# A change to a kernel

A Trainium2 kernel in raw Bass. Each change is traced through the code before it is run; then its result is given, and at the end why.

## The inputs

From the reference program:

~~~python
D_MODEL = 1024
BATCH = 1
SEQ = 512
DEPTH = 1
MEM_LEN = 256
RMS_EPS = 1e-6
SB_HEADS = 16
SB_HEAD_DIM = 64
SB_WIDTH = SB_HEADS * SB_HEAD_DIM
SB_BLOCK = 128
SSM_EXPAND = 2
SSM_INNER = SSM_EXPAND * D_MODEL
SSM_HEAD_DIM = 64
SSM_HEADS = SSM_INNER // SSM_HEAD_DIM
SSM_GROUPS = 4
SSM_STATE = 128
SSM_CONV = 4
SSM_CHUNK = 128
SSM_CONV_DIM = SSM_INNER + 2 * SSM_GROUPS * SSM_STATE
XA_HEADS = 4
XA_HEAD_DIM = D_MODEL // XA_HEADS
FFN_HIDDEN = ((8 * D_MODEL + 767) // 768) * 256
IN_SIZES = (SB_WIDTH, SB_WIDTH, SB_WIDTH, SSM_INNER, SSM_CONV_DIM, SSM_HEADS, D_MODEL, D_MODEL)
IN_WIDTH = 3 * SB_WIDTH + SSM_INNER + SSM_CONV_DIM + SSM_HEADS + 2 * D_MODEL
D_MIX = D_MODEL
ATT_HEADS = 8
ATT_KV_HEADS = 2
ATT_HEAD_DIM = 64
WINDOW = 128
ATT_BLOCK = 128
GLA_HEADS = 4
GLA_DK = 64
GLA_DV = 128
GLA_GATE_RANK = 16
GLA_TAU = 16.0
GLA_CHUNK = 64
PEER_HEADS = 8
PEER_QDIM = 256
N_KEYS = 128
N_EXPERTS = N_KEYS * N_KEYS
PEER_TOPK = 16
PEER_BLOCK = 128
NORM_EPS = 1e-6
def setup_inputs(seed=0):
    out = dict(first_inputs(seed))
    for name, value in second_inputs(seed + 1).items():
        if name != "x":
            out[name + "_2"] = value
    return out
def setup_inputs(seed=0):
    import zlib
    import numpy as np
    out = dict(_drawn_inputs(seed))
    spreads = {}
    factors = {'conv_b': 6.051,
     'g_ssm_norm': 4.271,
     'g_post_mix': 3.417,
     'g_pre_xa': 4.412,
     'g_mem': 2.973,
     'g_post_xa': 4.338,
     'g_pre_ffn': 4.05,
     'g_post_ffn': 5.765,
     'b_ada_2': 7.166,
     'norm1_w_2': 8.0,
     'attn_sinks_2': 35.856,
     'gla_gate_up_2': 2.737,
     'gla_gate_bias_2': 8.0,
     'gla_norm_w_2': 8.0,
     'norm2_w_2': 8.0,
     'peer_wq_2': 7.557,
     'peer_subkeys_2': 7.551,
     'peer_u_2': 8.0,
     'peer_v_2': 7.494,
     'final_norm_w_2': 7.352}
    for name, (base, spread) in spreads.items():
        noise = np.random.default_rng([zlib.crc32(name.encode()), seed]).standard_normal(out[name].shape)
        drawn = base * np.exp(spread * noise) if base else spread * noise
        out[name] = __import__('jax').numpy.asarray(drawn.astype(out[name].dtype))
    for name, factor in factors.items():
        out[name] = (out[name] * factor).astype(out[name].dtype)
    return out
~~~

## The kernel

This version passes the check below. Parts that the changes do not touch are left out, as marked.

~~~python
import numpy as np
import concourse.bass as bass
from concourse import mybir
F32 = mybir.dt.float32
F32R = mybir.dt.float32r
U32 = mybir.dt.uint32
ACT = mybir.ActivationFunctionType
ALU = mybir.AluOpType
AX = mybir.AxisListType.X
P = 128
D = 1024
T = 512
NT = T // P
KD = D // P
MEM = 256
# ... lines 16 to 53 left out
C_IOTA = C_SWA + 2 * P
C_END = C_IOTA + P
def constant_matrices():
    r = np.arange(P)[:, None]
    c = np.arange(P)[None, :]
    parts = [r == c, -(r >= c).astype(np.float32), -np.ones((P, P)), r <= c, r > c, np.ones((P, P))]
    for level in range(LEVELS):
        half = 1 << level
        parts.append((r // (2 * half) == c // (2 * half)) & (r % (2 * half) < half) & (c % (2 * half) >= half))
    parts.append(np.where(c > r, 0.0, -1e30))
    parts.append(np.where(c <= r, 0.0, -1e30))
    parts.append(np.broadcast_to(np.arange(P), (P, P)))
    return np.concatenate([np.asarray(x, np.float32) for x in parts], axis=1)
V_PRE, V_MEM, V_XA, V_FFN, V_N1, V_N2, V_C = (KD * i for i in range(7))
V_SSM = 7 * KD
V_CB = V_SSM + 16
V_CW = V_CB + 24
V_BADA = V_CW + 96
V_GLAN = V_BADA + 48
# ... lines 73 to 78 stand in the diff
        view = w.rearrange("(k p) n -> p k n", p=P)
        first = len(chunks)
        for k0 in range(0, ktiles, WK):
            kn = min(WK, ktiles - k0)
            chunks.append((len(groups), k0, kn, [(view[:, k0:k0 + kn, c0:c1], dst, c1 - c0) for c0, c1, dst in segments]))
        groups.append((name, first, len(chunks) - 1, jobs, evac))
    def plain(name, w, c0, n, ktiles=KD, jobs=4, evac="av"):
        for i in range(n):
            group(f"{name}{i}", w, [(c0 + 512 * i, c0 + 512 * i + 512, 0)], ktiles, jobs, evac)
    def vector_chunks(w, i):
        view = w.rearrange("(k p) n -> p k n", p=P)
        for k0 in range(0, KD, WK):
            chunks.append((None, k0, WK, [(view[:, k0:k0 + WK, 512 * i:512 * i + 512], 0, 512)]))
    w_in, w_in2 = a["w_in"], a["w_in_2"]
    plain("q", w_in, OFF_Q, 2)
    plain("k", w_in, OFF_K, 2)
    plain("v", w_in, OFF_V, 2)
    plain("br", a["w_br_att"], 0, 2)
    plain("ga", w_in, OFF_GA, 2, evac="a")
    plain("xbc", w_in, OFF_XBC, 6, evac="a")
    group("dt", w_in, [(OFF_DT, OFF_DT + P, 0)], jobs=1, evac="a")
    plain("z", w_in, OFF_Z, 4, evac="a")
    plain("gs", w_in, OFF_GS, 2, evac="a")
    plain("bs", a["w_br_ssm"], 0, 2, 16, evac="v")
    plain("mix", a["w_mix_out"], 0, 2, evac="v")
    plain("xk", a["w_xkv"], 0, 2)
    plain("xv", a["w_xkv"], 1024, 2)
    plain("xq", a["w_xq"], 0, 2)
# ... lines 107 to 114 stand in the diff
    group("in2", w_in2, [(OFF2_GK, OFF2_GK + 256, 0), (OFF2_AK + 64, OFF2_AK + 128, 256), (OFF2_AK, OFF2_AK + 64, 320),
                         (OFF2_GLR, OFF2_GLR + 16, 384)])
    group("in3", w_in2, [(OFF2_GG, OFF2_GG + 512, 0)], evac="a")
    group("in4", w_in2, [(OFF2_GV, OFF2_GV + 512, 0)])
    plain("out", a["w_out_2"], 0, 2, evac="v")
    plain("pq", a["peer_wq_2"], 0, 4, evac="a")
    return groups, chunks
def build_program(nc, a, out):
    from contextlib import ExitStack
    GROUPS, CHUNKS = weight_stream(a)
    G = {name: g for g, (name, *_) in enumerate(GROUPS)}
    acc_before = [sum(x[3] for x in GROUPS[:g]) for g in range(len(GROUPS) + 1)]
    act_evacs = [sum("a" in x[4] for x in GROUPS[:g]) for g in range(len(GROUPS) + 1)]
    dve_evacs = [sum("v" in x[4] for x in GROUPS[:g]) for g in range(len(GROUPS) + 1)]
    last_of_group = {x[2]: g for g, x in enumerate(GROUPS)}
    landed_count = [16 * sum(len(CHUNKS[m][3]) for m in range(n % WSLOTS, n + 1, WSLOTS)) for n in range(len(CHUNKS))]
    plain = [c[0] is not None for c in CHUNKS]
    open_chunks_before = [sum(plain[m] and m not in last_of_group for m in range(n)) for n in range(len(CHUNKS) + 1)]
    plain_before = [sum(plain[:n]) for n in range(len(CHUNKS) + 1)]
# ... lines 134 to 139 left out
    with ExitStack() as ctx:
        def sem(name):
            return ctx.enter_context(nc.semaphore(name))
        CONST = 16512
# ... lines 144 to 150 left out
        A = M + 16 * KB
        TT = A + 48 * KB
# ... lines 153 to 155 left out
        vec = at("vec", CONST, 8, [P, V_END])
# ... lines 157 to 172 left out
        smx = stat[:, 64:72]
# ... lines 174 to 229 left out
        mem_n = at("mem_n", TT, 16, [P, 2, D])
        mhi = at("mhi", A, 32, [P, KD, MEM], F32R)
        mlo = at("mlo", A, 40, [P, KD, MEM], F32R)
        kx = at("kx", A, 16, [P, KD, MEM])
        vx = at("vx", A, 24, [P, 2, D])
        qx = at("qx", A, 32, [P, KD, T])
        px = at("px", TT, 16, [P, 2, 4, MEM])
        ptx = at("ptx", TT, 0, [P, 8, T])
# ... lines 238 to 324 left out
        ps = ctx.enter_context(nc.psum_tensor("ps", [P, 8, 512], F32))
        def b4(bank, n=4):
            return ps[:, bank, :].rearrange("p (n c) -> p n c", n=n)
# ... lines 328 to 364 left out
        S = {}
        def s(name):
            if name not in S:
                S[name] = sem(name)
            return S[name]
        def row_count(b, k):
            r = 16 * b + k
            return r % RING, r // RING + 1
        def tile_count(m):
            return m % STREAM, stream_base[m % STREAM] + 16 * (m // STREAM + 1)
        def block_of(kind, t, h):
            return BLOCKS.index((kind, t, h))
        def top_done(t, h):
            return TOP_ORDER.index((t, h)) + 1
        def used(eng, n):
            if n in last_of_group:
                eng.wait_ge(acc_ready, acc_before[last_of_group[n] + 1])
            else:
                eng.wait_ge(w_used, open_chunks_before[n + 1])
        def go_of(c, h):
            return ps[:, 2 * (c // 2) + h % 2, 256 * (c % 2) + P * (h // 2):256 * (c % 2) + P * (h // 2) + P]
        def bank_of(first, k):
            return (4 * (G[first] % 2) + k) % 8
        def part_count(r, half, i):
# ... lines 389 to 394 stand in the diff
            x_tiles = a["x"][0].rearrange("(i p) d -> p i d", p=P)
            for i in range(0, NT, 2):
                sp.dma_start(x_res[:, i:i + 2, :], x_tiles[:, i:i + 2, :]).then_inc(x_landed[i // 2], 16)
            sp.dma_start(cst[:], a["cst"]).then_inc(consts_landed, 16)
            sp.dma_start(vec[:], a["vec"]).then_inc(consts_landed, 16)
            sp.dma_start(row[:, 0:R_END], a["row"].broadcast_to((P, R_END))).then_inc(consts_landed, 16)
            for n in range(NCHUNK):
                _, _, kn, segments = CHUNKS[n]
                if n >= WSLOTS:
                    if plain[n - WSLOTS]:
                        sp.wait_ge(w_lo, plain_before[n - WSLOTS + 1])
                    else:
                        sp.wait_ge(s("vector_used"), vector_before[n - WSLOTS + 1])
                for src, dst, width in segments:
                    sp.dma_start(wraw[:, n % WSLOTS, 0:kn, dst:dst + width], src).then_inc(landed[n % WSLOTS], 16)
            sp.wait_ge(tr_ready, KD * 5)
            for m in range(2 * NKEYS):
                if m < STREAM:
                    sp.wait_ge(w_hi, plain_before[max(range(m, NCHUNK, WSLOTS)) + 1])
# ... lines 414 to 433 left out
        def scalar_program(act):
            steps = [0]
            rounded = [0]
            def link(ins):
                steps[0] += 1
                ins.then_inc(act_step, 1)
                act.wait_ge(act_step, steps[0])
            def round_upto(n_last):
                while rounded[0] <= min(n_last, NCHUNK - 1):
# ... lines 443 to 450 left out
                    act.activation(whi[:, n % WSLOTS, 0:kn, :], wraw[:, n % WSLOTS, 0:kn, :], ACT.Copy).then_inc(w_hi, 1)
            def group(g, jobs, evac):
                round_upto(ahead(GROUPS[g][2]))
                for j in jobs:
                    acc_wait(act, g, j)
                    ins = evac(j, 4 * (g % 2) + j)
                ins.then_inc(act_evac, 1)
            def to_features(dst, base_tile, scale=1.0, n=T):
                return lambda j, bank: act.activation(dst[:, base_tile + j, :], ps[:, bank, 0:n], ACT.Copy, scale=scale)
            def to_tokens(dst, half):
                return lambda j, bank: act.activation(dst[:, j, 512 * half:512 * half + 512], ps[:, bank, :], ACT.Copy)
# ... lines 462 to 498 left out
            def rms_round(r, gain, first):
                for k in range(KD):
                    act.wait_ge(tr_ready, KD * r + k + 1)
                    act.activation(hhi[:, k, :], ps[:, bank_of(first, k), :], ACT.Copy, scale=vec[:, gain + k:gain + k + 1]).then_inc(h_hi, 1)
# ... lines 503 to 511 left out
            for i in range(2):
                group(G[f"q{i}"], (0, 1), to_features(q_t, 4 * i, SB_DIM ** -0.5))
            for i in range(2):
                group(G[f"k{i}"], (0, 1), to_features(k_t, 4 * i))
# ... lines 516 to 518 left out
            def log_part(h):
# ... lines 520 to 526 left out
                link(act.activation(sb_l[:, h % 2, :], sb_l[:, h % 2, :], ACT.Exp, scale=-1.0))
                act.activation(sb_l[:, h % 2, :], sb_l[:, h % 2, :], ACT.Ln, bias=1.0).then_inc(l_ready, 1)
            def weights_part(h):
                zb = 3 * (h % 2)
                act.wait_ge(tail_ready, h + 1)
                act.activation(sb_w[:, h % 2, 0:512], ps[:, zb, :], ACT.Exp)
                act.activation(sb_w[:, h % 2, 512:1024], ps[:, zb + 1, :], ACT.Exp)
                act.activation(sb_w[:, h % 2, 1024:1280], ps[:, zb + 2, 0:256], ACT.Exp).then_inc(w_ready, 1)
            def round_heads(hp):
                act.wait_ge(o_ready, 2 * hp + 2)
                act.activation(ohi[:, hp, :], ps[:, 6 + hp % 2, :], ACT.Copy).then_inc(o_hi, 1)
# ... lines 538 to 545 left out
            for i in range(2):
                group(G[f"br{i}"], (0, 1), to_features(attbr, 4 * i))
            for i in range(2):
                group(G[f"ga{i}"], range(4), lambda j, bank: act.activation(gate_a[:, 4 * i + j, :], ps[:, bank, :], ACT.Sigmoid))
            def silu_tiles(f):
                dst = [xst, xst, xst, xst, b_t, c_t][f]
                for j in range(4):
# ... lines 553 to 555 left out
                    act.activation(dst[:, j, :], cacc[:, j, :], ACT.Silu, bias=vec[:, V_CB + 4 * f + j:V_CB + 4 * f + j + 1]).then_inc(s("xs_ready"), 1)
            def x_tokens(f):
                for j in range(2):
                    act.wait_ge(s("xtr_ready"), 4 * f + j + 1)
                    act.activation(xs[:, :, P * (4 * f + j):P * (4 * f + j + 1)], b4(4 * (G[f"xbc{f}"] % 2) + j), ACT.Copy).then_inc(s("xtok_ready"), 1)
            for f in range(6):
                if f == 0:
                    act.wait_ge(s("merged_done"), 8)
                def copy_raw(j, bank):
                    if f >= 1:
                        act.wait_ge(s("conv_ready"), 4 * f)
                    return act.activation(raw[:, j, 3:515], ps[:, bank, :], ACT.Copy)
# ... lines 568 to 572 left out
                if f == 0:
                    act.activation(csil, vec[:, V_C:V_C + KD], ACT.Silu)
            group(G["dt"], (0,), lambda j, bank: act.activation(dt_t[:, :], ps[:, bank, :], ACT.Copy))
            act.preload_act_table_set("natural_log_exp_and_others")
            act.activation(nega, row[:, R_ALOG:R_ALOG + 32], ACT.Exp).then_inc(s("dt_act"), 1)
            act.wait_ge(s("dt_dve"), 1)
            link(act.activation(dtb[:], dta[:], ACT.Abs))
            link(act.activation(dtb[:], dtb[:], ACT.Exp, scale=-1.0))
            act.activation(dtb[:], dtb[:], ACT.Ln, bias=1.0).then_inc(s("dt_act"), 1)
            act.wait_ge(s("acs_ready"), 1)
            act.activation(eacs[:], b4(5)[:, :, 0:32], ACT.Exp)
            act.activation(ecd[:], b4(5)[:, :, 32:64], ACT.Exp)
            act.activation(dta[:], b4(5)[:, :, 32:64], ACT.Copy).then_inc(s("dt_act"), 1)
            act.wait_ge(s("dt_dve"), 3)
            act.activation(dtb[:], dtb[:], ACT.Exp).then_inc(s("dt_act"), 1)
            act.wait_ge(s("dt_dve"), 4)
            for u in range(16):
# ... lines 590 to 592 left out
                for e in range(8):
                    h = 8 * g + e
                    ins = act.activation(xe[:, u % 2, e, :], xs[:, c, SSM_P * h:SSM_P * h + SSM_P], ACT.Copy, scale=dtw[:, c, h:h + 1])
                ins.then_inc(s("xe_ready"), 1)
                act.wait_ge(s("cb_ready"), u + 1)
                act.activation(btok[:, u % 2, :], ps[:, 4, P:2 * P], ACT.Copy).then_inc(s("btok_ready"), 1)
                act.wait_ge(s("seg_ready"), u + 1)
                act.activation(dec[:, u % 2, 0:4, :], b4(2 * (u % 2)), ACT.Exp)
                act.activation(dec[:, u % 2, 4:8, :], b4(2 * (u % 2) + 1), ACT.Exp).then_inc(s("dec_ready"), 1)
# ... lines 602 to 613 left out
            for n in range(0, 16, 2):
                i, g = n % 4, n // 4
                ysl = xs[:, i, 512 * g:512 * g + 512]
                act.activation(ysl, ysl, ACT.Copy, scale=rstdy[:, n:n + 1]).then_inc(s("ysc_ready"), 1)
            gates_s(1)
            for f in range(16):
                act.wait_ge(s("ytr_ready"), f + 1)
                act.activation(yhi[:, :, P * f:P * f + P], b4((f + 4) % 8), ACT.Copy, scale=vec[:, V_SSM + f:V_SSM + f + 1]).then_inc(s("yhi_ready"), 1)
            for i in range(2):
                round_upto(ahead(GROUPS[G[f"bs{i}"]][2]))
                for k in range(4 * i, 4 * i + 4):
                    act.wait_ge(s("merged_s"), k + 1)
                    act.activation(mix_hi[:, k, :], merged[:, k, :], ACT.Copy).then_inc(o_hi, 1)
            act.dma_start(mem_s[:], a["mem"][0].rearrange("(i p) d -> p i d", p=P)).then_inc(s("vectors_landed"), 16)
            act.wait_ge(s("vectors_landed"), 16)
            for i in range(2):
                if i:
                    act.wait_ge(s("msq_ready"), 1)
                act.activation(mem_n[:, 0, :], mem_s[:, i, :], ACT.Square, accum_out=ssq[:, i:i + 1]).then_inc(s("msq_ready"), 1)
            root(meps[:, 0:2])
            act.dma_start(grow[:], a["g_post_mix"].broadcast_to((P, D))).then_inc(grow_landed, 16)
            act.wait_ge(s("memn_ready"), 2)
            first_parts(1, "mix")
            round_upto(ahead(GROUPS[G["mix1"]][2]))
# ... lines 638 to 653 stand in the diff
            for i in range(2):
                group(G[f"xq{i}"], (0, 1), to_features(qx, 4 * i, XA_DIM ** -0.5))
            for i in range(NT):
                act.wait_ge(s("xmax_ready"), i + 1)
# ... lines 658 to 667 stand in the diff
            act.dma_start(grow[:], a["g_post_xa"].broadcast_to((P, D))).then_inc(grow_landed, 16)
            act.preload_act_table_set("sqrt_and_others")
            first_parts(2, "xo")
            second_parts(2, "xo")
            rms_round(2, V_FFN, "gu0")
            def round_gu(f):
                for j in range(2):
                    act.wait_ge(dve_evac, dve_evacs[G[f"gu{f}"] + 1])
                    act.activation(guhi[:, 2 * f + j, :], gtmp[:, f % 2, j, :], ACT.Copy).then_inc(s("gu_hi"), 1)
            for f in range(11):
                def gate_up(j, bank):
                    if f >= 2:
                        act.wait_ge(s("gu_lo"), 2 * (f - 1))
                    return act.activation(gtmp[:, f % 2, j, :], ps[:, bank, :], ACT.Silu)
                group(G[f"gu{f}"], (0, 1), gate_up)
                round_gu(f)
            act.preload_act_table_set("sqrt_and_others")
            round_upto(ahead(GROUPS[G["dn0"]][2]))
# ... lines 686 to 695 left out
            for k in range(KD):
                act.wait_ge(s("aff_ready"), k + 1)
                act.activation(hhi[:, k, :], haff[:, k, :], ACT.Copy).then_inc(h_hi, 1)
            group(G["in0"], (0, 1), to_features(aq_t, 0, 0.125))
            group(G["in1"], (0, 1), lambda j, bank: act.activation([ak_t, av_t][j][:, :], ps[:, bank, :], ACT.Copy))
            group(G["in2"], (0, 1), to_features(gk_t, 0))
# ... lines 702 to 706 left out
            for t2 in range(2):
                act.activation(neg_la[:, t2, :], ps[:, 4 + t2, :], ACT.Copy, scale=-1.0)
            act.activation(la_t[:, 0, :], ps[:, 4, :], ACT.Abs)
            link(act.activation(la_t[:, 1, :], ps[:, 5, :], ACT.Abs))
            link(act.activation(la_t[:], la_t[:], ACT.Exp, scale=-1.0))
            act.activation(la_t[:], la_t[:], ACT.Ln, bias=1.0).then_inc(s("gla_act"), 1)
            def level_decay(lv):
# ... lines 714 to 716 left out
                act.activation(d[:], d[:], ACT.Exp, scale=-1.0).then_inc(s("gdec_ready"), 1)
            def gla_part(b):
                if b == 0:
                    act.wait_ge(s("bcs_ready"), 8)
                    act.activation(q_in[:], b_cs[:], ACT.Exp).then_inc(s("gla_act"), 1)
                    act.activation(g_dl[:], b_cs[:, :, P - 1::P], ACT.Exp).then_inc(s("gla_act"), 1)
                if b == 1:
                    act.wait_ge(s("bd_ready"), 1)
                    act.activation(k_out[:], k_out[:], ACT.Exp).then_inc(s("gla_act"), 1)
# ... lines 726 to 728 left out
            def sw_exp(b):
# ... lines 730 to 732 left out
                for h in range(SW_HEADS):
                    act.activation(sw[:, h, lo:], sw[:, h, lo:], ACT.Exp, bias=st[:, 8 + h:9 + h], accum_out=st[:, 16 + h:17 + h])
                act.activation(st[:, 24:32], st[:, 24:32], ACT.Exp).then_inc(s("sw_exp"), 1)
            sw_exp(0)
            for b in range(NT):
                if b + 1 < NT:
                    sw_exp(b + 1)
                for n in range(4):
                    if n % 2 == 0:
# ... lines 742 to 745 left out
                        act.activation(sw_pt[:, 4 * n:4 * n + 4, :][:, m, :], b4(4 + n)[:, m, :], ACT.Copy).then_inc(s("sw_pta"), 1)
                act.wait_ge(s("sw_o"), b + 1)
                act.activation(hhi[:, 0:4, P * b:P * b + P], b4(4), ACT.Copy).then_inc(s("sw_ohi"), 1)
                gla_part(b)
            for c in range(NT):
                act.wait_ge(s("ktr_ready"), c + 1)
                act.activation(k_tok[:, c, :], ps[:, 4 + c, 0:256], ACT.Copy).then_inc(s("ktok_ready"), 1)
# ... lines 753 to 763 left out
            for c in range(NT):
                act.wait_ge(s("gotr_ready"), c + 1)
                act.activation(hhi[:, 4:8, P * c:P * c + P], b4(c), ACT.Copy, scale=go_gain).then_inc(s("go_hi"), 1)
# ... lines 767 to 773 left out
            for k in range(KD):
                act.wait_ge(s("aff_ready"), KD + k + 1)
                act.activation(hhi[:, k, :].rearrange("p (a t) -> p a t", a=2), haff2[:, :, k, :], ACT.Copy).then_inc(h_hi, 1)
# ... lines 777 to 779 left out
            def query_tiles(i):
                return lambda j, bank: act.activation(pq_t[:, i % 2, j, :], ps[:, bank, :], ACT.Copy)
            for i in range(4):
                group(G[f"pq{i}"], range(4), query_tiles(i))
                if i == 0:
                    for n in range(2):
                        act.wait_ge(tr_ready, KD * 5 + 2 * n + 1)
                        act.activation(h2_s[:, n, 0:512], ps[:, 4 * (1 - G["pq0"] % 2) + 2 * n, :], ACT.Copy)
                        act.wait_ge(tr_ready, KD * 5 + 2 * n + 2)
                        act.activation(h2_s[:, n, 512:1024], ps[:, 4 * (1 - G["pq0"] % 2) + 2 * n + 1, :], ACT.Copy).then_inc(s("h2_ready"), 1)
# ... lines 790 to 793 left out
                act.activation(sc0[:, 2 * i:2 * i + 2, :, :].rearrange("p a b c -> p (a b c)"), ps[:, b0, :], ACT.Copy).then_inc(s("sc_ready"), 1)
                for t in range(1, NT):
                    ins = act.activation(stg[:, i % 2, t - 1, :], ps[:, b0 + t, :], ACT.Copy)
# ... lines 797 to 799 left out
            def row_gelu(t, h):
                act.wait_ge(s("head_done"), top_done(t, h))
                act.activation(gates_g[:, t, TOPK * h:TOPK * h + TOPK], gates_g[:, t, TOPK * h:TOPK * h + TOPK], ACT.Exp,
# ... lines 803 to 805 left out
            for n in range(NKEYS):
# ... lines 807 to 814 left out
                if n == 112:
                    act.wait_ge(s("head_done"), top_done(3, PEER_HEADS - 1))
                    act.activation(gates_d[:], gates_d[:], ACT.Exp).then_inc(s("gates_exp"), 1)
            act.wait_ge(s("slots_tr"), 1)
            act.activation(slot_t[:].rearrange("p a t -> p (a t)"), ps[:, 2:4, :].rearrange("p a b -> p (a b)")[:, 0:3 * ND], ACT.Copy).then_inc(s("slots_ready"), 1)
            act.wait_ge(s("slots_ready"), 1)
            link(act.activation(slot_n[:], slot_t[:, 0:2, :], ACT.Copy, scale=-1.0))
            for b in range(ND // 4):
# ... lines 823 to 828 left out
                for m in HOT_ACT:
                    c = 4 * b + m
                    ins = act.activation(hot1[:, b % 2, m, :], hot1[:, b % 2, m, :], ACT.Relu, bias=slot_t[:, 0, c:c + 1], scale=slot_n[:, 0, c:c + 1])
# ... lines 832 to 841 left out
        def gpsimd_program(pool):
            rests = [0]
            def rest_upto(n_last):
                while rests[0] <= min(n_last, NCHUNK - 1):
# ... lines 846 to 851 left out
                    pool.tensor_tensor(wlo[:, n % WSLOTS, 0:kn, :], wraw[:, n % WSLOTS, 0:kn, :],
                                       whi[:, n % WSLOTS, 0:kn, :].bitcast(F32), ALU.subtract).then_inc(w_lo, 1)
# ... lines 854 to 900 left out
            after("mix1")
# ... lines 902 to 957 left out
        def tensor_program(pe):
            def transpose(dst, src):
                return pe.transpose(dst, src, ident)
            def evacuated(name):
                g = G[name]
                pe.wait_ge(act_evac, act_evacs[g + 1])
                pe.wait_ge(dve_evac, dve_evacs[g + 1])
# ... lines 965 to 1049 left out
            evacuated("v1")
# ... lines 1051 to 1107 left out
            evacuated("dt")
# ... lines 1109 to 1113 left out
            pe.matmul(b4(5)[:, :, 0:32], cst[:, C_LE:C_LE + P], adt[:], start=True, stop=True)
            pe.matmul(b4(5)[:, :, 32:64], cst[:, C_ONE:C_ONE + P], adt[:], start=True, stop=True).then_inc(s("acs_ready"), 1)
# ... lines 1116 to 1152 left out
            evacuated("gs0")
            for f in range(16):
                if f == 4:
                    evacuated("gs1")
                if f >= 8:
                    pe.wait_ge(s("yhi_ready"), f - 7)
                    pe.wait_ge(s("ylo_ready"), f - 7)
                for i in range(NT):
                    ins = transpose(ps[:, (f + 4) % 8, P * i:P * i + P], xs[:, i, P * f:P * f + P])
                ins.then_inc(s("ytr_ready"), 1)
            def y_halves(n):
                pe.wait_ge(s("yhi_ready"), max(12, 2 * n + 2))
                pe.wait_ge(s("ylo_ready"), max(12, 2 * n + 2))
            def mix_halves(n):
                pe.wait_ge(o_hi, 8 + 2 * n + 2)
                pe.wait_ge(o_lo, 8 + 2 * n + 2)
            for i in range(2):
                features(G[f"bs{i}"], lambda k: yhi[:, :, P * k:P * k + P], lambda k: ylo[:, k, :], before=y_halves)
# ... lines 1171 to 1181 stand in the diff
            for i in range(2):
                g = G[f"xv{i}"]
                def pick(j, slot, kk, k):
                    t, c = slice(P * (j // 2), P * (j // 2) + P), slice(256 * (j % 2), 256 * (j % 2) + 256)
                    return mhi[:, k, t], mlo[:, k, t], whi[:, slot, kk, c], wlo[:, slot, kk, c], ps[:, 4 * (g % 2) + j, 0:256]
                project(g, pick)
            evacuated("xv1")
            transpose_normed(1, "xq0")
            for i in range(2):
# ... lines 1191 to 1213 stand in the diff
            pe.wait_ge(s("pt_dve"), 4)
            for d in range(KD):
                h = d // 2
                for mt in range(2):
                    ins = pe.matmul(ps[:, d, :], vx[:, mt, P * d:P * d + P], ptx[:, 2 * h + mt, :], start=mt == 0, stop=mt == 1)
                ins.then_inc(s("ox_ready"), 1)
            pe.wait_ge(o_hi, 16 + KD)
            pe.wait_ge(o_lo, 16 + KD)
            for i in range(2):
                tokens(G[f"xo{i}"], ohi, olo, tile_by_tile=i == 1)
            transpose_normed(2, "gu0", "xo")
            leads = [0]
            def modulation(bank):
                i = leads[0]
                leads[0] += 1
                pe.wait_ge(s("vector_used"), 4 * (i + 1))
                for c in range(4):
                    ins = pe.matmul(ps[:, bank, 4 * (i // 11) + c:4 * (i // 11) + c + 1], mod_acc[:, i % 2, P * c:P * c + P], cst[:, C_ONE:C_ONE + 1], start=True, stop=True)
# ... lines 1232 to 1247 left out
            evacuated("in3")
# ... lines 1249 to 1255 left out
            evacuated("in4")
# ... lines 1257 to 1359 left out
            def sub_scores(i):
                evacuated(f"pq{i}")
# ... lines 1362 to 1368 left out
            for i in range(4):
# ... lines 1370 to 1374 left out
                if i == 0:
                    evacuated("out1")
# ... lines 1377 to 1413 left out
        def vector_program(v):
            steps = [0]
            def link(ins):
                steps[0] += 1
                ins.then_inc(dve_step, 1)
                v.wait_ge(dve_step, steps[0])
            def col(base, k):
                return vec[:, base + k:base + k + 1]
            def group(g, jobs, evac):
                for j in jobs:
                    acc_wait(v, g, j)
                    ins = evac(j, 4 * (g % 2) + j)
                ins.then_inc(dve_evac, 1)
            def to_features(dst, base_tile, scale=None, n=T):
                def evac(j, bank):
                    if scale is None:
                        return v.tensor_copy(dst[:, base_tile + j, :], ps[:, bank, 0:n])
                    return v.tensor_scalar(dst[:, base_tile + j, :], ps[:, bank, 0:n], scale, None, ALU.mult)
                return evac
# ... lines 1433 to 1447 left out
            def newton(root, mid, y, t, dst, i):
# ... lines 1449 to 1453 left out
                link(v.scalar_tensor_tensor(dst[:, c], t[:, c], 3.0, y[:, c], ALU.subtract, ALU.mult))
# ... lines 1455 to 1489 left out
            def rms_rest(r, gain, first):
                for k in range(KD):
# ... lines 1492 to 1494 left out
                    v.scalar_tensor_tensor(hlo[:, k, :], ps[:, bank_of(first, k), :], col(gain, k), hhi[:, k, :].bitcast(F32), ALU.mult, ALU.subtract).then_inc(h_ready, 1)
            def affine(r, mod, first, dst, low):
                for k in range(KD + 1):
# ... lines 1498 to 1501 left out
                    if k:
# ... lines 1503 to 1505 left out
                        v.tensor_tensor(low(hlo[:, k - 1, :]), dst(k - 1), low(hhi[:, k - 1, :]).bitcast(F32), ALU.subtract).then_inc(h_ready, 1)
# ... lines 1507 to 1515 left out
            for i in range(2):
                group(G[f"q{i}"], (2, 3), to_features(q_t, 4 * i, SB_DIM ** -0.5))
            for i in range(2):
                group(G[f"k{i}"], (2, 3), to_features(k_t, 4 * i))
# ... lines 1520 to 1529 left out
            def rest_heads(hp):
                v.wait_ge(o_hi, hp + 1)
                v.tensor_tensor(olo[:, hp, :], ps[:, 6 + hp % 2, :], ohi[:, hp, :].bitcast(F32), ALU.subtract).then_inc(o_lo, 1)
# ... lines 1533 to 1539 left out
            for i in range(2):
                group(G[f"br{i}"], (2, 3), to_features(attbr, 4 * i))
# ... lines 1542 to 1549 left out
            def x_tokens(f):
                for j in range(2, 4):
                    v.wait_ge(s("xtr_ready"), 4 * f + j + 1)
                    v.tensor_copy(xs[:, :, P * (4 * f + j):P * (4 * f + j + 1)], b4(4 * (G[f"xbc{f}"] % 2) + j)).then_inc(s("xtok_ready"), 1)
            for f in range(6):
# ... lines 1555 to 1559 left out
                for tap in range(4):
                    for j in range(4):
                        w = col(V_CW, 24 * tap + 4 * f + j)
# ... lines 1563 to 1571 left out
            v.tensor_tensor(dta[:], b4(6)[:, :, 0:32], row[:, R_DTB:R_DTB + 32].unsqueeze(1).to_broadcast([P, NT, 32]), ALU.add).then_inc(s("dt_dve"), 1)
# ... lines 1573 to 1578 left out
            v.tensor_tensor(dtb[:], dta[:], b4(5)[:, :, 0:32], ALU.subtract).then_inc(s("dt_dve"), 1)
# ... lines 1580 to 1625 left out
            for f in range(16):
                v.wait_ge(s("yhi_ready"), f + 1)
                v.scalar_tensor_tensor(ylo[:, f, :].rearrange("p (i t) -> p i t", i=NT), b4((f + 4) % 8), col(V_SSM, f), yhi[:, :, P * f:P * f + P].bitcast(F32),
                                       ALU.mult, ALU.subtract).then_inc(s("ylo_ready"), 1)
            def merged_low(k):
                v.wait_ge(o_hi, 8 + k + 1)
                v.tensor_tensor(olo[:, k, :], merged[:, k, :], mix_hi[:, k, :].bitcast(F32), ALU.subtract).then_inc(o_lo, 1)
            v.wait_ge(act_evac, act_evacs[G["gs1"] + 1])
            for i in range(2):
                g = G[f"bs{i}"]
                for j in range(4):
                    k = 4 * i + j
                    acc_wait(v, g, j)
                    ins = v.tensor_tensor(gate_s[:, k, :], gate_s[:, k, :], ps[:, 4 * (g % 2) + j, :], ALU.mult)
                    if j < 3:
                        link(ins)
                    else:
                        ins.then_inc(dve_evac, 1)
                        v.wait_ge(dve_evac, dve_evacs[g + 1])
                    v.tensor_tensor(merged[:, k, :], merged[:, k, :], gate_s[:, k, :], ALU.add).then_inc(s("merged_s"), 1)
                    if j:
                        merged_low(k - 1)
                merged_low(4 * i + 3)
            v.wait_ge(s("msq_ready"), 2)
            inverse_root(rstd[:, 0:2], meps[:, 0:2], ssq[:, 0:2], D)
            for i in range(2):
                v.tensor_scalar(mem_n[:, i, :], mem_s[:, i, :], rstd[:, i:i + 1], None, ALU.mult).then_inc(s("memn_ready"), 1)
            u_first(1, "mix")
# ... lines 1654 to 1669 stand in the diff
            for i in range(2):
                group(G[f"xq{i}"], (2, 3), to_features(qx, 4 * i, XA_DIM ** -0.5))
            def xa_max(i):
                p4 = slice(4 * (i % 2), 4 * (i % 2) + 4)
# ... lines 1674 to 1680 stand in the diff
                if i + 1 < NT:
                    xa_max(i + 1)
                p4 = slice(4 * (i % 2), 4 * (i % 2) + 4)
                v.wait_ge(s("pexp_ready"), 4 * (i + 1))
# ... lines 1685 to 1691 stand in the diff
            norm_tiles(2, "xo")
            rms_rest(2, V_FFN, "gu0")
            def modulation_sum(i):
                if i >= 2:
                    v.wait_ge(s("mod_mm"), i - 1)
                acc = mod_acc[:, i % 2, :]
                for n in vector_order[4 * i:4 * i + 4]:
                    k0 = CHUNKS[n][1]
                    v.wait_ge(landed[n % WSLOTS], landed_count[n])
                    for kk in range(WK):
                        if k0 + kk == 0:
                            ins = v.tensor_scalar(acc, wraw[:, n % WSLOTS, kk, :], csil[:, 0:1], None, ALU.mult)
                        else:
                            ins = v.scalar_tensor_tensor(acc, wraw[:, n % WSLOTS, kk, :], csil[:, k0 + kk:k0 + kk + 1], acc, ALU.mult, ALU.add)
                        if kk == 0:
                            link(ins)
                    ins.then_inc(s("vector_used"), 1)
                    v.wait_ge(s("vector_used"), vector_before[n + 1])
            def modulation_out(i, name):
                v.wait_ge(s("mod_mm"), i + 1)
# ... lines 1712 to 1720 stand in the diff
                v.wait_ge(act_evac, act_evacs[g + 1])
                group(g, (2, 3), lambda j, bank: v.tensor_tensor(gtmp[:, f % 2, j - 2, :], gtmp[:, f % 2, j - 2, :], ps[:, bank, :], ALU.mult))
                for j in range(2):
                    v.wait_ge(s("gu_hi"), 2 * f + j + 1)
                    v.tensor_tensor(gulo[:, 2 * f + j, :], gtmp[:, f % 2, j, :], guhi[:, 2 * f + j, :].bitcast(F32), ALU.subtract).then_inc(s("gu_lo"), 1)
            def finish_modulation():
                v.wait_ge(s("mod_mm"), 12)
                v.tensor_copy(modc[:, 40:48], ps[:, 4 * (G["dn0"] % 2) + 3, 0:8]).then_inc(s("mod_out"), 2)
                v.wait_ge(s("mod_out"), 12)
                v.tensor_tensor(modc, modc, vec[:, V_BADA:V_BADA + 48], ALU.add).then_inc(s("mod_out"), 1)
                v.wait_ge(s("mod_out"), 13)
                for mod, gain in enumerate((V_N1, V_N2)):
                    mc = modc[:, 24 * mod + 8:24 * mod + 16]
                    link(v.scalar_tensor_tensor(mc, mc, 1.0, vec[:, gain:gain + 8], ALU.add, ALU.mult))
            finish_modulation()
            norm_tiles(3, "dn")
            affine(3, 0, "in0", lambda k: haff[:, k, :], lambda view: view)
            group(G["in0"], (2, 3), to_features(aq_t, 0, 0.125))
            group(G["in1"], (2, 3), to_features(gq_t, -2, 0.125))
# ... lines 1740 to 1742 left out
            v.tensor_scalar(go_gain, col(V_GLAN, 0), -0.5, None, ALU.mult)
            v.wait_ge(s("avtr_ready"), 1)
            v.tensor_copy(av_s[:], b4(6)).then_inc(s("av_ready"), 1)
            def sw_max(b):
# ... lines 1747 to 1757 left out
                link(v.tensor_reduce(st[:, 0:8], sw[:, :, lo:], AX, ALU.max))
                link(v.tensor_tensor(st[:, 0:8], st[:, 0:8], row[:, R_SINK:R_SINK + 8], ALU.max))
                v.tensor_scalar(st[:, 8:16], st[:, 0:8], -1.0, None, ALU.mult)
                v.tensor_tensor(st[:, 24:32], row[:, R_SINK:R_SINK + 8], st[:, 0:8], ALU.subtract).then_inc(s("sw_max"), 1)
            def level_difference(lv):
                half = 1 << lv
                view = b_cs[:].rearrange("p a (n l) -> p (a n) l", l=2 * half)
                v.tensor_tensor(gl_ds[lv % 2][:].rearrange("p a (n l) -> p (a n) l", l=2 * half), view,
                                view[:, :, half - 1:half].to_broadcast([P, T // half, 2 * half]), ALU.subtract).then_inc(s("gd_ready"), 1)
# ... lines 1767 to 1778 left out
            def chunk_decays():
                b_chunks = b_cs[:].rearrange("p a (c l) -> p (a c) l", c=NT)
                v.tensor_tensor(k_out[:].rearrange("p a (c l) -> p (a c) l", c=NT), b_chunks[:, :, P - 1:P].to_broadcast([P, 8, P]), b_chunks, ALU.subtract).then_inc(s("bd_ready"), 1)
# ... lines 1782 to 1784 left out
            for b in range(NT):
# ... lines 1786 to 1797 left out
                for n in (1, 3):
                    v.wait_ge(s("sw_tr"), 4 * b + n + 1)
                    m = slice(1, 4, 2) if b == 0 else slice(0, 4)
                    v.tensor_copy(sw_pt[:, 4 * n:4 * n + 4, :][:, m, :], b4(4 + n)[:, m, :]).then_inc(s("sw_ptd"), 1)
# ... lines 1802 to 1804 left out
                v.tensor_tensor(hlo[:, 0:4, P * b:P * b + P], b4(4), hhi[:, 0:4, P * b:P * b + P].bitcast(F32), ALU.subtract).then_inc(s("sw_olo"), 1)
            def level_masks(lv):
                mask = cst[:, C_GLA + P * lv:C_GLA + P * lv + P] if lv < LEVELS else ident
                for h in range(GLA_HEADS):
                    v.wait_ge(s("att_ready"), 4 * lv + h + 1)
                    if lv == 0:
                        ins = v.tensor_tensor(gl_a[:, h], b4(h), mask.unsqueeze(1).to_broadcast([P, NT, P]), ALU.mult)
                    else:
                        v.wait_ge(s("att_masked"), 4 * (lv - 1) + h + 1)
                        ins = v.copy_predicated(gl_a[:, h], mask.bitcast(U32).unsqueeze(1).to_broadcast([P, NT, P]), b4(h))
# ... lines 1815 to 1841 left out
            def go_scaled(c):
# ... lines 1843 to 1848 left out
                link(v.scalar_tensor_tensor(go_rstd[:, c, :], t, 3.0, y, ALU.subtract, ALU.mult))
# ... lines 1850 to 1859 left out
            for c in range(NT):
                v.wait_ge(s("go_hi"), c + 1)
                v.scalar_tensor_tensor(hlo[:, 4:8, P * c:P * c + P], b4(c), go_gain, hhi[:, 4:8, P * c:P * c + P].bitcast(F32), ALU.mult, ALU.subtract).then_inc(s("go_lo"), 1)
# ... lines 1863 to 1881 left out
            def top_keys(t, h, between=lambda: None):
# ... lines 1883 to 1928 left out
                if t in GATHERED:
                    link(v.tensor_reduce(pick_f[:], onehot[:], AX, ALU.add))
                    link(v.scalar_tensor_tensor(expf[:], pick_f[:, 0, :], float(NKEYS), pick_f[:, 1, :], ALU.mult, ALU.add))
                    v.tensor_copy(expert[:, t, c], expf[:])
                    link(v.tensor_scalar(gates_g[:, t, c], bv[:], bv[:, 0:1], None, ALU.subtract))
                else:
                    v.tensor_reduce(pick_d[:, t - 2, :, c], onehot[:], AX, ALU.add)
                    link(v.tensor_scalar(gates_d[:, t - 2, c], bv[:], bv[:, 0:1], None, ALU.subtract))
# ... lines 1937 to 1962 left out
            def scale_gates():
                gd = gates_d[:].rearrange("p t (h k) -> p (t h) k", k=TOPK)
                v.wait_ge(s("gates_exp"), 1)
                link(v.tensor_reduce(gsum_d[:], gd, AX, ALU.add))
# ... lines 1967 to 2038 left out
def lay_out(inputs):
# ... lines 2040 to 2043 left out
    arrays = {
        "x": i["x"], "mem": i["mem"], "w_in": i["w_in"][0], "w_br_att": i["w_br_att"][0], "w_br_ssm": i["w_br_ssm"][0],
        "w_mix_out": i["w_mix_out"][0], "w_xq": i["w_xq"][0], "w_xkv": i["w_xkv"][0], "w_xo": i["w_xo"][0],
        "w_gu": i["w_gu"][0], "w_down": i["w_down"][0], "w_ada_2": i["w_ada_2"][0], "w_in_2": i["w_in_2"][0],
# ... lines 2048 to 2054 left out
        "vec": np.concatenate([cols(i["g_pre_mix"][0]), cols(i["g_mem"][0]), cols(i["g_pre_xa"][0]), cols(i["g_pre_ffn"][0]),
# ... lines 2056 to 2071 left out
~~~

## The check

Each version is built for the chip and then run in the instruction-level simulator with its race detector on. The run must end, and the outputs must be finite and agree with the reference within bounds. A version can fail by a data race, a semaphore race, a deadlock, NaN or inf, wrong values, a read of memory that it has not written, or a refusal by the build. The simulator fills memory that was never written with NaN and refuses most reads of bytes that still belong to an earlier tile.

## Change 1, to the kernel above

~~~diff
--- before.py
+++ after.py
@@ -73,6 +73,7 @@
 V_END = V_GLAN + 1
 R_DTB, R_ALOG, R_DSK, R_SINK = 0, 32, 64, 96
 R_END = 104
+VECTORS = [(i,) for i in range(4)] + [(4, 5)] + [(i,) for i in range(6, 12)]
 def weight_stream(a):
     groups, chunks = [], []
     def group(name, w, segments, ktiles=KD, jobs=4, evac="av"):
@@ -107,8 +108,8 @@
     plain("xo", a["w_xo"], 0, 2, evac="v")
     for i in range(11):
         group(f"gu{i}", a["w_gu"], [(256 * i, 256 * i + 256, 0), (FFN + 256 * i, FFN + 256 * i + 256, 256)])
-        vector_chunks(a["w_ada_2"], i)
-    vector_chunks(a["w_ada_2"], 11)
+        for n in VECTORS[i]:
+            vector_chunks(a["w_ada_2"], n)
     plain("dn", a["w_down"], 0, 2, KF, evac="v")
     group("in0", w_in2, [(OFF2_AQ, OFF2_AQ + 512, 0)])
     group("in1", w_in2, [(OFF2_AK, OFF2_AK + 512, 0)])
@@ -389,6 +390,8 @@
             return 2 * NT * (r - 1) + NT * half + i + 1
         def acc_wait(eng, g, j):
             eng.wait_ge(acc_ready, acc_before[g] + j + 1)
+        def mem_t(k):
+            return ps[:, 4 * (G["mix0"] % 2) + k // 2, MEM * (k % 2):MEM * (k % 2) + MEM]
         block = ctx.enter_context(nc.Block())
         NCHUNK = len(CHUNKS)
         def sync_program(sp):
@@ -638,16 +641,16 @@
             for i in range(NT):
                 part_square(1, "mix", 1, i)
             for k in range(KD):
-                act.wait_ge(s("mtr_ready"), k + 1)
-                act.activation(mhi[:, k, :], ps[:, k, 0:MEM], ACT.Copy, scale=vec[:, V_MEM + k:V_MEM + k + 1]).then_inc(s("m_hi"), 1)
+                act.wait_ge(s("mtr_ready"), k // 2 + 1)
+                act.activation(mhi[:, k, :], mem_t(k), ACT.Copy, scale=vec[:, V_MEM + k:V_MEM + k + 1]).then_inc(s("m_hi"), 1)
             for i in range(NT):
                 u_root_of(i)
+            group(G["xk0"], (0, 1), to_features(kx, 0, n=MEM))
             for i in range(NT):
                 x_square(1, i)
+            group(G["xk1"], (0, 1), to_features(kx, 4, n=MEM))
             for i in range(NT):
                 x_root_of(i)
-            for i in range(2):
-                group(G[f"xk{i}"], (0, 1), to_features(kx, 4 * i, n=MEM))
             for i in range(2):
                 group(G[f"xv{i}"], (0, 1), lambda j, bank: act.activation(vx[:, j // 2, 512 * i + 256 * (j % 2):512 * i + 256 * (j % 2) + 256], ps[:, bank, 0:256], ACT.Copy))
             rms_round(1, V_XA, "xq0")
@@ -658,10 +661,10 @@
                 if i >= 2:
                     act.wait_ge(s("ptr_ready"), 2 * (i - 1))
                 for h in range(XA_HEADS):
-                    act.activation(px[:, i % 2, h, :], ps[:, 2 * (i % 2) + h // 2, 256 * (h % 2):256 * (h % 2) + 256], ACT.Exp,
+                    act.activation(px[:, i % 2, h, :], ps[:, 2 * (i % 3) + h // 2, 256 * (h % 2):256 * (h % 2) + 256], ACT.Exp,
                                    bias=snm[:, 4 * (i % 2) + h:4 * (i % 2) + h + 1], accum_out=ssum[:, 4 * (i % 2) + h:4 * (i % 2) + h + 1]).then_inc(s("pexp_ready"), 1)
                 act.wait_ge(s("ptr_ready"), 2 * i + 1)
-                act.activation(ptx[:, 0:4, P * i:P * i + P], b4(4 + 2 * (i % 2)), ACT.Copy).then_inc(s("pt_act"), 1)
+                act.activation(ptx[:, 0:4, P * i:P * i + P], b4(6), ACT.Copy).then_inc(s("pt_act"), 1)
             for d in range(0, KD):
                 act.wait_ge(s("ox_ready"), d + 1)
                 act.activation(ohi[:, d, :], ps[:, d, :], ACT.Copy).then_inc(o_hi, 1)
@@ -1171,11 +1174,12 @@
             for i in range(2):
                 tokens(G[f"mix{i}"], mix_hi, olo, before=mix_halves)
             pe.wait_ge(s("memn_ready"), 2)
-            evacuated("mix1")
+            evacuated("mix0")
             for k in range(KD):
                 for i in range(2):
-                    ins = transpose(ps[:, k, P * i:P * i + P], mem_n[:, i, P * k:P * k + P])
-                ins.then_inc(s("mtr_ready"), 1)
+                    ins = transpose(mem_t(k)[:, P * i:P * i + P], mem_n[:, i, P * k:P * k + P])
+                if k % 2:
+                    ins.then_inc(s("mtr_ready"), 1)
             pe.wait_ge(s("m_lo"), KD)
             for i in range(2):
                 features(G[f"xk{i}"], lambda k: mhi[:, k, :], lambda k: mlo[:, k, :], n=MEM)
@@ -1191,23 +1195,25 @@
                 features(G[f"xq{i}"], hh, hl, fresh=None if i else 1)
             evacuated("xq1")
             def xa_scores(i):
-                if i >= 2:
-                    pe.wait_ge(s("pexp_ready"), 4 * (i - 1))
+                if i >= 3:
+                    pe.wait_ge(s("pexp_ready"), 4 * (i - 2))
                 for h in range(XA_HEADS):
                     for d in range(2):
-                        ins = pe.matmul(ps[:, 2 * (i % 2) + h // 2, 256 * (h % 2):256 * (h % 2) + 256],
+                        ins = pe.matmul(ps[:, 2 * (i % 3) + h // 2, 256 * (h % 2):256 * (h % 2) + 256],
                                         qx[:, 2 * h + d, P * i:P * i + P], kx[:, 2 * h + d, :], start=d == 0, stop=d == 1)
                 ins.then_inc(s("xs_mm"), 1)
-            xa_scores(0)
+            for i in range(3):
+                xa_scores(i)
             for i in range(NT):
-                if i + 1 < NT:
-                    xa_scores(i + 1)
+                if i == 1:
+                    xa_scores(3)
                 pe.wait_ge(s("px_ready"), i + 1)
-                if i >= 2:
-                    pe.wait_ge(s("pt_act"), i - 1)
-                    pe.wait_ge(s("pt_dve"), i - 1)
+                if i:
+                    pe.wait_ge(s("pt_act"), i)
                 for n in range(8):
-                    ins = transpose(ps[:, 4 + 2 * (i % 2) + n // 4, P * (n % 4):P * (n % 4) + P], px[:, i % 2, n // 2, P * (n % 2):P * (n % 2) + P])
+                    if i and n == 4:
+                        pe.wait_ge(s("pt_dve"), i)
+                    ins = transpose(ps[:, 6 + n // 4, P * (n % 4):P * (n % 4) + P], px[:, i % 2, n // 2, P * (n % 2):P * (n % 2) + P])
                     if n % 4 == 3:
                         ins.then_inc(s("ptr_ready"), 1)
             pe.wait_ge(s("pt_act"), 4)
@@ -1654,16 +1660,16 @@
             for i in range(NT):
                 u_second(1, "mix", i)
             for k in range(KD):
-                v.wait_ge(s("m_hi"), k + 1)
-                v.scalar_tensor_tensor(mlo[:, k, :], ps[:, k, 0:MEM], col(V_MEM, k), mhi[:, k, :].bitcast(F32), ALU.mult, ALU.subtract).then_inc(s("m_lo"), 1)
+                v.wait_ge(s("m_hi"), 2 * (k // 2) + 2)
+                v.scalar_tensor_tensor(mlo[:, k, :], mem_t(k), col(V_MEM, k), mhi[:, k, :].bitcast(F32), ALU.mult, ALU.subtract).then_inc(s("m_lo"), 1)
             for i in range(NT):
                 u_added(1, i)
+            group(G["xk0"], (2, 3), to_features(kx, 0, n=MEM))
             for i in range(NT):
                 x_middle(1, i)
+            group(G["xk1"], (2, 3), to_features(kx, 4, n=MEM))
             for i in range(NT):
                 x_scaled(1, i)
-            for i in range(2):
-                group(G[f"xk{i}"], (2, 3), to_features(kx, 4 * i, n=MEM))
             for i in range(2):
                 group(G[f"xv{i}"], (2, 3), lambda j, bank: v.tensor_copy(vx[:, j // 2, 512 * i + 256 * (j % 2):512 * i + 256 * (j % 2) + 256], ps[:, bank, 0:256]))
             rms_rest(1, V_XA, "xq0")
@@ -1674,7 +1680,7 @@
                 v.wait_ge(s("xs_mm"), i + 1)
                 if i >= 2:
                     v.wait_ge(s("pexp_ready"), 4 * (i - 1))
-                link(v.tensor_reduce(smx[:, p4], ps[:, 2 * (i % 2):2 * (i % 2) + 2, :].rearrange("p b (h m) -> p (b h) m", h=2), AX, ALU.max))
+                link(v.tensor_reduce(smx[:, p4], ps[:, 2 * (i % 3):2 * (i % 3) + 2, :].rearrange("p b (h m) -> p (b h) m", h=2), AX, ALU.max))
                 v.tensor_scalar(snm[:, p4], smx[:, p4], -1.0, None, ALU.mult).then_inc(s("xmax_ready"), 1)
             xa_max(0)
             for i in range(NT):
@@ -1685,7 +1691,7 @@
                 link(v.reciprocal(srec[:, p4], ssum[:, p4]))
                 v.tensor_tensor(px[:, i % 2], px[:, i % 2], srec[:, p4].unsqueeze(2).to_broadcast([P, XA_HEADS, MEM]), ALU.mult).then_inc(s("px_ready"), 1)
                 v.wait_ge(s("ptr_ready"), 2 * i + 2)
-                v.tensor_copy(ptx[:, 4:8, P * i:P * i + P], b4(5 + 2 * (i % 2))).then_inc(s("pt_dve"), 1)
+                v.tensor_copy(ptx[:, 4:8, P * i:P * i + P], b4(7)).then_inc(s("pt_dve"), 1)
             for d in range(KD):
                 v.wait_ge(o_hi, 16 + d + 1)
                 v.tensor_tensor(olo[:, d, :], ps[:, d, :], ohi[:, d, :].bitcast(F32), ALU.subtract).then_inc(o_lo, 1)
@@ -1712,9 +1718,8 @@
                 v.tensor_copy(modc[:, 4 * i:4 * i + 4], ps[:, 4 * (G[name] % 2) + 3, 0:4]).then_inc(s("mod_out"), 1)
             for f in range(11):
                 g = G[f"gu{f}"]
-                modulation_sum(f)
-                if f == 10:
-                    modulation_sum(11)
+                for n in VECTORS[f]:
+                    modulation_sum(n)
                 if f < 10:
                     acc_wait(v, g, 3)
                     modulation_out(f, f"gu{f + 1}")
~~~

### Trace

**Step 1. The hunks.**
- `VECTORS`: 4 + 1 + 6 = 11 entries, with vectors 4 and 5 together at index 4 and vector 11 at index 10.
- `weight_stream`: chunk order becomes gu4, v4, v5, gu5, v6, … gu9, v10, gu10, v11. It affects the `wraw` slots.
- `mem_t(k)`: PSUM bank `4*(G["mix0"]%2)+k//2`, half `k%2`.
- ACT: `mtr_ready` threshold is halved, `mhi` is written from `mem_t`, and the xk0/xk1 evacuations move between the root, square and root loops.
- ACT cross attention: score banks `2*(i%3)`, transposes in bank 6.
- PE: `evacuated("mix0")` instead of mix1, `mtr_ready` incremented for odd k, three score slots, transposes in banks 6 and 7, new waits.
- DVE: `m_hi` threshold, `mem_t`, moved xk evacuations, score banks, bank 7, modulation order.

**Step 2. Modulation order.** Does each vector still precede its matmul, and is `mod_acc` free? `modulation_sum(i)` waits `mod_mm >= i - 1`, and `modulation_out(f)` waits `mod_mm >= f + 1`.
- f=0: sum(0), then out(0) needs the matmul of vector 0, which needs `vector_used` 4. This is met.
- f=4: sum(4) waits 3 and sum(5) waits 4. out(3) at f=3 already waited for 4. sum(5) writes slot 1, last read by vector 3, which is finished. out(4) then waits 5, and the PE needs `vector_used` 20, with 24 given.
- f=5: sum(6) waits 5, satisfied by out(4). It writes slot 0, whose reader was vector 4. Vector 5 in slot 1 is untouched.
- f=9: sum(10) waits 9, already passed at f=8. f=10: sum(11) waits 10, passed by out(9).

`finish_modulation` waits 12, and vectors 10 and 11 both exist by then. The column rule `4 * (i // 11) + c` is keyed on the PE's call count, which is unchanged. All twelve vectors occur once and in ascending order.

**Step 3. Can the chunk stream jam at gu4, v4, v5, gu5?** SP waits for `vector_used` before it reuses a vector slot, and `w_lo` for a plain one. The DVE reaches sum(4) and sum(5) after finishing gu3. Sum(5)'s only PE dependency is vector 3's matmul, which out(3) has already waited for. The v4 and v5 landings need slots of earlier chunks. These are gu4's, freed by ACT and Pool rounding, or v4's, freed by the DVE's own earlier sums. ACT at gu4 may round ahead into gu5, which then needs v4 and v5 consumed. The DVE can do that, since it needs nothing from ACT's gu4 evacuation until after both sums. The semaphore targets `landed_count`, `plain_before` and `open_chunks_before` are recomputed from `CHUNKS`. The bodies of `ahead`, the `whi` reuse wait and `vector_order` are left out. No cycle appears in the printed lines.

**Step 4. Memory transposes.** Are the four banks free? G is consecutive for mix0, mix1, xk0, xk1, so `mem_t` covers mix0's parity and mix1 lies in the other four banks. `evacuated("mix0")` waits for the DVE evacuation of mix0. Could ACT's squares for half 0 still be reading those banks? The body of `first_parts` is left out. The printed ACT order puts `first_parts(1, "mix")` before the half-1 squares, but no printed line ties it to the PE's transposes. This remains an unseen point here.

Two k share a bank. PE writes k=0 (i=0,1), then k=1 (i=0,1), and increments once. ACT waits `k // 2 + 1`: 1,1,2,2,…,4,4, and the PE gives exactly 4. So ACT enters a bank only after both halves are written. The DVE waits `2 * (k // 2) + 2`: 2,2,4,4,…,8,8, so ACT has left the bank. The Trainium skill's PSUM page makes any two engines in the same bank and quadrant collide, reads included, and these thresholds keep them apart. The new operand `mem_t(k)[:, P*i:P*i+P]` is 128 fp32 columns inside a 256-column half, which is legal.

**Step 5. Who next overwrites these banks?** xk0 has the parity of mix0. `pe.wait_ge(s("m_lo"), KD)` comes first; m_lo=8 follows all eight mhi reads and all mlo reads. xk1 takes mix1's banks. m_lo=8 follows, on the DVE, `u_second(1, "mix", i)`, and through m_hi it follows ACT's half-1 squares.

Is `mhi` now written too early over operands of mix1? The transposes are issued after mix1's matmuls. The TensorE page says matmuls complete in program order, so `mtr_ready` implies those reads are over.

**Step 6. Moved xk evacuations.** Does the interleaving deadlock? ACT runs: u roots, xk0, x_square, xk1, x roots. DVE runs: u_added, xk0, x_middle, xk1, x_scaled. PE needs m_lo and the weights for xk0 and xk1; m_lo and xk0's weights are available before, and ACT rounds xk1's at the start of its xk0 group. ACT's xk0 does not need x_middle; u_added needs only the u roots; x_square follows u_added; x_middle follows x_square; x roots follow x_middle. Each engine's list respects that chain. `kx` at A+16 KB (8 KB) is now written before the x squares finish, and the addresses written by `x_square`, `x_middle` and `x_scaled` are in lines left out. mhi and mlo at A+32..48 were already live during those steps. Copy sits in every table set, per the ScalarE page, so no set is missing.

**Step 7. Score banks.** Scores 0,1,2,3 go to banks (0,1), (2,3), (4,5), (0,1); transposes go to 6 and 7. `evacuated("xq1")` precedes them and is cumulative.
- `xa_scores(3)` at i=1 waits `pexp_ready >= 4`: all four exps of tile 0 are done. The DVE maximum of tile 0 preceded them through `xmax_ready`.
- `xa_max(3)` waits xs_mm 4. The PE issues scores 3 before waiting for `px_ready` 2, so the DVE at i=2 finds it.
- ACT's exp(i) and the DVE's max(i+1) read banks 2(i%3) and 2((i+1)%3), always different.

Within a bank, head 0 completes both d before head 1's start flag clears the bits, so no partial sum is lost.

**Step 8. Single transpose buffers.** At i=1 PE waits `pt_act >= 1` and writes bank 6. At n=4 it waits `pt_dve >= 1` and writes bank 7. ACT reads bank 6 after `2 * i + 1`, the DVE bank 7 after `2 * i + 2`. At i=3 the waits are 3 and 3, given by tiles 0 to 2. ACT's exp into `px[i % 2]` at i=2 waits ptr_ready 2, meaning tile 0's transposes are finished.

Cycle test for i=1: PE scores(3) ← exp 0 ← max 0; px 1 ← exp 1 ← ACT copy 0 ← ptr 1. No edge returns. Before the output matmuls in banks 0 to 7, `pt_act` 4 and `pt_dve` 4 show every exp and copy finished.

**Step 9. Weighing.** No printed line yields a fault. The riskiest new access is the transposes into mix0's banks while mix1 is still being evacuated, closed by `evacuated("mix0")` and the disjoint parity, save for the left-out ACT squares. Next comes `kx` written earlier, with unseen scratch addresses. If either hidden point fails, a data race would be met first. The forecast is a pass.

Verdict before the run: it passes the check (chance of passing: 82 in 100).

### Result

The version passed the check. It also gave the right result on a Trainium2 chip.

## Why change 1 passed

A near version failed with a data race:

~~~text
PsumBankConflict: PSUM bank conflict (core 0): DVE READ(ps) and the earlier Activation READ(ps) both use PSUM bank 4, partitions 0-31, and nothing orders them: the earlier instruction is Activation instruction #610 and engine DVE is only synchronized with Activation instructions through #609.
Prior Instruction I-18866 : ACT Activation wait:S[mtr_ready]>=1 out=[dt.float32r@mhi_103_set+256:[[2048, 128], [1, 256]]] in=[dt.float32@ps_set+2304:[[4096, 128], [1, 256]], 0, dt.float32@vec_50_set+9:[[241, 128], [1, 1]], 0] func=ActivationFunctionType.Copy  update:S[m_hi]++1
[cut]
~~~

From that version to this one:

~~~diff
--- before.py
+++ after.py
@@ -1661,5 +1661,5 @@
                 u_second(1, "mix", i)
             for k in range(KD):
-                v.wait_ge(s("m_hi"), k + 1)
+                v.wait_ge(s("m_hi"), 2 * (k // 2) + 2)
                 v.scalar_tensor_tensor(mlo[:, k, :], mem_t(k), col(V_MEM, k), mhi[:, k, :].bitcast(F32), ALU.mult, ALU.subtract).then_inc(s("m_lo"), 1)
             for i in range(NT):
~~~

The easiest place to break is the memory transposes, where two values of `k` now share one PSUM bank: `mem_t(k)` puts them in bank `4 * (G["mix0"] % 2) + k // 2`, in halves `k % 2`. ACT and DVE both read these banks, so ACT may still read the odd half while DVE starts on the even half.

`v.wait_ge(s("m_hi"), 2 * (k // 2) + 2)` prevents this. DVE waits for 2, 2, 4, 4, 6, 6, 8, 8, so both ACT reads of the bank have ended.

The near version waited for `k + 1`. Its message shows the pair: the earlier ACT read has input `ps_set+2304`, which is 4 × 512 + 256, bank 4, second half, and output `mhi` at 256, so k = 1. DVE was synchronized only through #609, likely k = 0, so its unordered read is likely its own k = 0 read, after `m_hi` 1. The columns differ, the bank does not.

The rule is in the message and on the Trainium skill's PSUM page: two engines in one bank and quadrant collide, reads against reads included. On the PE side, `ins.then_inc(s("mtr_ready"), 1)` only for odd `k` keeps ACT out until both halves are written.

The trace in hindsight. The forecast was right. Step 4 decided it: it listed the waits 2, 2, 4, 4, …, 8, 8, tied them to the bank rule with reads included, and so named the fault that the near version shows. Steps 7 and 8 recount correctly: scores 3 reuse banks 0 and 1 after `pexp_ready` 4, and the transposes in banks 6 and 7 wait for 1, 2, 3.

Step 3 rested on the unseen `ahead`, step 4 on the unseen `first_parts`, step 6 on unseen scratch addresses and an assumed chain for `u_added`, `x_square` and `x_middle`. The pass settles these doubts for the simulator's check; the chip run gave the right result.

To carry over. When a change packs two results into one PSUM bank that two engines read in turn, check that the second engine's wait covers the first engine's last read of the whole bank, not only of its own columns.
